# A change to a kernel

A Trainium2 kernel in Tile for eight cores. Each change is traced through the code before it is run; then its result is given, and at the end why.

## The inputs

From the reference program:

~~~python
D_MODEL = 2048
BATCH = 1
SEQ = 256
DEPTH = 1
POOL_WINDOWS = (2, 4, 8, 16)
POOL_GROUPS = 4
POOL_GROUP_DIM = D_MODEL // 16
POOL_WIDTH = POOL_GROUPS * POOL_GROUP_DIM
SB_HEAD_DIM = 128
SB_HEADS = D_MODEL // 256
SB_WIDTH = SB_HEADS * SB_HEAD_DIM
SB_BLOCK = 128
GLA_HEADS = 4
GLA_DK = D_MODEL // 16
GLA_DV = D_MODEL // 16
GLA_KEY_WIDTH = GLA_HEADS * GLA_DK
GLA_WIDTH = GLA_HEADS * GLA_DV
GLA_RANK = 16
GLA_TAU = 16.0
GLA_CHUNK = 64
N_BRANCH = 3
D_FF = ((8 * D_MODEL // 3 + 255) // 256) * 256
RMS_EPS = 1e-6
IN_WIDTHS = (POOL_WIDTH, SB_WIDTH, SB_WIDTH, SB_WIDTH,
             GLA_KEY_WIDTH, GLA_KEY_WIDTH, GLA_WIDTH, GLA_WIDTH, GLA_RANK,
             N_BRANCH * D_MODEL)
IN_COLS = POOL_WIDTH + 3 * SB_WIDTH + 2 * GLA_KEY_WIDTH + 2 * GLA_WIDTH + GLA_RANK + N_BRANCH * D_MODEL
kernel_name = "hybrid_pool_stickbreak_gla_gated"
_first_inputs = setup_float32
_narrow_inputs = setup_float32
~~~

The reference program's inputs, by name, type and shape, before any split over the cores:

~~~text
x: bfloat16 [1, 256, 2048]
c: bfloat16 [1, 2048]
w_ada: bfloat16 [1, 2048, 12288]
b_ada: bfloat16 [1, 12288]
g_norm1: bfloat16 [1, 2048]
w_in: bfloat16 [1, 2048, 11792]
w_pool: bfloat16 [1, 4, 128, 128]
pool_scale: bfloat16 [1, 4, 128]
sb_q_gain: bfloat16 [1, 128]
sb_k_gain: bfloat16 [1, 128]
gla_w_a2: bfloat16 [1, 16, 512]
gla_b_a2: bfloat16 [1, 512]
gla_out_gain: bfloat16 [1, 128]
w_br_pool: bfloat16 [1, 512, 2048]
w_br_sb: bfloat16 [1, 1024, 2048]
w_br_gla: bfloat16 [1, 512, 2048]
w_out: bfloat16 [1, 2048, 2048]
g_norm2: bfloat16 [1, 2048]
w_ff_gate: bfloat16 [1, 2048, 5632]
w_ff_up: bfloat16 [1, 2048, 5632]
w_ff_down: bfloat16 [1, 5632, 2048]
~~~

## The kernel

This version passes the check below. Parts that the changes do not touch are left out, as marked.

~~~python
import numpy as np
import ml_dtypes
from concourse import mybir, bass
BF = mybir.dt.bfloat16
F32 = mybir.dt.float32
U8 = mybir.dt.uint8
AF = mybir.ActivationFunctionType
OP = mybir.AluOpType
P = 128
D = 2048
KT = 16
FF = 704
EPS = 1e-6
LEVELS = (64, 32, 16, 8, 4, 2, 1)
RSP = float(P ** -0.5)
def input_shard_spec():
    return {}
def _consts():
    j = np.arange(P)[:, None]
    i = np.arange(P)[None, :]
    lower = (j > i).astype(np.uint8)
    upper = (j <= i).astype(np.uint8)
# ... lines 23 to 28 left out
    cst = np.concatenate([lower] + sums + [upper] + masks + [j == i], 1).astype(np.uint8)
# ... lines 30 to 41 left out
def kernel(tc, ins, outs):
# ... lines 43 to 48 left out
    par_d = nc.inline_tensor(par_np, name="par_tab")
    eye_d = nc.inline_tensor(np.eye(P, dtype=np.uint8), name="eye_tab")
    pid = nc.sync.partition_id()
    par = pid % 2
    pg = pid // 2
    vpid = nc.vector.partition_id()
    w_in = ins["w_in"][0]
    w_ada = ins["w_ada"][0]
    x = ins["x"][0]
    last = []
    def after(a, b):
        tc.add_manual_dep(a.ins, b.ins.name,
                          mybir.DependencyInfo(mybir.DependencyClass.Sync, mybir.DependencyReason.DATA), reason="order")
    def wload(dst, src, depth=3, gate=None):
        i_ = nc.sync.dma_start(out=dst, in_=src)
        if gate is not None:
            after(i_, gate)
        elif len(last) >= depth:
            after(i_, last[-depth])
        last.append(i_)
        return i_
    def kload(dst, src, parts=2, gate=None):
        v = src.rearrange("(k p) c -> p k c", p=P)
        n = dst.shape[1] // parts
        for h in range(parts):
            wload(dst[:, h * n:(h + 1) * n, :], v[:, h * n:(h + 1) * n, :], gate=gate if h == 0 else None)
    with tc.sbuf_pool(name="w", bufs=1) as wp, tc.sbuf_pool(name="s", bufs=1) as sp, \
            tc.psum_pool(name="ps", bufs=8) as pp:
        def ps(name, shape=None, dt=F32):
            return pp.tile(shape or [P, 512], dt, name=name, tag="p", bufs=8)
        def w8(name, n=256):
            return wp.tile([P, KT, n], BF, name=name, tag="w8", bufs=8)
        stg = sp.tile([P, P], BF, name="stg")
        nc.vector.memset(stg[:], 0.0)
        eye8 = sp.tile([P, P], U8, name="eye8")
        spid = nc.scalar.partition_id()
        nc.scalar.dma_start(out=eye8[:], in_=eye_d[:, :])
        nc.scalar.dma_start(out=stg[0:16, :], in_=ins["c"][0].rearrange("(k i) -> k i", i=P))
        bada = ins["b_ada"][0].rearrange("(j r c i) -> j r c i", j=6, r=8, c=2)
        nc.scalar.dma_start(out=stg[16:28, :], in_=bada[:, bass.ds(spid, 1)].rearrange("j r c i -> j (r c) i"))
        nc.scalar.dma_start(out=stg[28:30, :], in_=ins["g_norm1"][0, bass.ds(spid * 256, 256)].rearrange("(c i) -> c i", i=P))
        nc.scalar.dma_start(out=stg[30:32, :], in_=ins["g_norm2"][0, bass.ds(spid * 256, 256)].rearrange("(c i) -> c i", i=P))
        gpid = nc.gpsimd.partition_id()
        nc.gpsimd.dma_start(out=stg[32:33, :], in_=ins["sb_q_gain"][:, :])
        nc.gpsimd.dma_start(out=stg[33:34, :], in_=ins["sb_k_gain"][:, :])
        nc.gpsimd.dma_start(out=stg[34:35, :], in_=ins["pool_scale"][0, bass.ds(gpid // 2, 1), :])
        nc.gpsimd.dma_start(out=stg[35:36, :], in_=ins["gla_out_gain"][:, :])
        wa_own = sp.tile([P, 2, 16], BF, name="wa_own")
        nc.scalar.dma_start(out=wa_own[:], in_=w_in[bass.ds(spid * 256, 256), 5632:5648].rearrange("(c p) a -> p c a", p=P))
        xt = []
        for t in range(2):
            xt_ = sp.tile([P, D], BF, name=f"x{t}", tag=f"e{t}")
            wload(xt_[:], x[t * P:(t + 1) * P, :])
            xt.append(xt_)
        wada = {}
        def load_ada(j):
            wada[j] = w8(f"wada{j}")
            kload(wada[j][:], w_ada[:, bass.ds(pid * 256 + j * D, 256)])
        load_ada(1)
        load_ada(0)
        mod = sp.tile([P, 12], F32, name="mod")
        m1f = sp.tile([P, 20], F32, name="m1")
        m1 = m1f[:].bitcast(BF)
        m1rf = sp.tile([P, 8, 20], F32, name="m1r")
        m1r = m1rf[:].bitcast(BF)
        vs = sp.tile([P, 256], BF, name="vs")
        vr = sp.tile([P, 8, 256], BF, name="vr")
        ys = [sp.tile([P, 256], BF, name=f"ys{i}") for i in range(2)]
        yr = [sp.tile([P, 8, 256], BF, name=f"yr{i}") for i in range(2)]
        ms = [sp.tile([P, 2, P], BF, name=f"ms{t}") for t in range(2)]
        mr = [sp.tile([P, 8, 2, P], BF, name=f"mr{t}") for t in range(2)]
        XW = (130, 129)
        xsf = [sp.tile([P, XW[t]], F32, name=f"xs{t}") for t in range(2)]
        xs = [b[:].bitcast(BF) for b in xsf]
        xrf = [sp.tile([P, 8, XW[t]], F32, name=f"xr{t}") for t in range(2)]
        xr = [b[:].bitcast(BF) for b in xrf]
        os_ = [sp.tile([P, 256], BF, name=f"os{t}") for t in range(2)]
# ... lines 126 to 128 left out
        def load_blk(name, off, width=P):
            if width == 256:
                wblk[name] = w8(name)
                kload(wblk[name][:], w_in[:, bass.ds(off, width)])
            else:
                wblk[name] = wp.tile([P, KT, width], BF, name=f"w_{name}", tag="w4", bufs=6)
                kload(wblk[name][:], w_in[:, bass.ds(off, width)])
        wA = wp.tile([P, KT, 144], BF, name="wA")
        kload(wA[:, :, 0:P], w_in[:, bass.ds(pg * 128 + par * 1024 + 3584, P)])
        cst8 = sp.tile([P, 17 * P], U8, name="cst8")
        sb8 = sp.tile([P, 384], U8, name="sb8")
        pmat = sp.tile([P, 384], BF, name="pmat")
        parc = sp.tile([P, 2], F32, name="parc")
        wa2 = sp.tile([16, P], BF, name="wa2")
        ba2 = sp.tile([1, P], BF, name="ba2")
        wpool = sp.tile([P, P], BF, name="wpool")
        wload(cst8[:], cst_d[:, :])
        nc.sync.dma_start(out=wa2[:], in_=ins["gla_w_a2"][0][:, bass.ds(pg * 128, 128)])
        nc.sync.dma_start(out=ba2[:], in_=ins["gla_b_a2"][:, bass.ds(pg * 128, 128)])
        load_blk("B", pg * 128 + (1 - par) * 4096)
        nc.sync.dma_start(out=sb8[:], in_=sb_d[:, :])
        nc.sync.dma_start(out=wpool[:], in_=ins["w_pool"][0][bass.ds(pg, 1)].rearrange("g c d -> (g c) d"))
        load_blk("Q", pid * 128 + 512)
        nc.sync.dma_start(out=pmat[:], in_=pool_d[bass.ds(pg, 1)].rearrange("g s t -> (g s) t"))
        nc.sync.dma_start(out=parc[:], in_=par_d[bass.ds(pid, 1)].rearrange("g s t -> (g s) t"))
        load_blk("K", pid * 128 + 1536)
        load_blk("V", pid * 128 + 2560)
        load_blk("R", pg * 128 + 5120)
        xo = sp.tile([P, 2, 256], BF, name="xo")
# ... lines 158 to 169 left out
        wl = wp.tile([P, KT, 384], BF, name="wl")
# ... lines 171 to 180 left out
        for i in range(6):
            t_ = wp.tile([P, D], BF, name=f"wd{i}", tag="w4", bufs=6)
# ... lines 183 to 185 left out
        ident = sp.tile([P, P], F32, name="ident")
        identb = sp.tile([P, P], BF, name="identb")
        nc.vector.tensor_copy(out=identb[:], in_=eye8[:])
        nc.vector.tensor_copy(out=ident[:], in_=eye8[:])
        ones = sp.tile([P, P], BF, name="ones")
        nc.vector.memset(ones[:], 1.0)
        mhalf = sp.tile([P, 2], F32, name="mhalf")
        nc.vector.memset(mhalf[:], -0.5)
        pst = ps("pst", [P, P], BF)
        nc.tensor.transpose(pst[:], stg[:], identb[:])
        col = sp.tile([P, 40], F32, name="col")
        nc.vector.tensor_copy(out=col[:], in_=pst[:, 0:40])
        th = sp.tile([P, KT], F32, name="th")
        hc = sp.tile([P, KT], F32, name="hc")
        cT = sp.tile([P, KT], BF, name="cT")
        nc.scalar.activation(th[:], col[:, 0:16], AF.Tanh, scale=0.5)
        nc.vector.tensor_scalar(out=hc[:], in0=col[:, 0:16], scalar1=0.5, scalar2=None, op0=OP.mult)
        nc.vector.scalar_tensor_tensor(out=cT[:], in0=th[:], scalar=1.0, in1=hc[:], op0=OP.add, op1=OP.mult)
        BAD, G1, G2, QG, KG, PSC, OG = 16, 28, 30, 32, 33, 34, 35
        def rsqrt_mean(buf):
            nc.gpsimd.tensor_tensor(out=buf, in0=buf, in1=mhalf[:, 0:buf.shape[-1]], op=OP.pow)
        def ada(j):
            for c in range(2):
                pm = ps("pm")
                for k in range(KT):
                    nc.tensor.matmul(pm[:, 0:1], wada[j][:, k, c * P:(c + 1) * P], cT[:, k:k + 1],
                                     start=(k == 0), stop=(k == KT - 1))
                i = 2 * j + c
                nc.vector.tensor_tensor(out=mod[:, i:i + 1], in0=pm[:, 0:1], in1=col[:, BAD + i:BAD + i + 1], op=OP.add)
        shared = [m1rf[:], vr[:]] + [b[:] for b in yr + mr + xrf]
        with tc.collective(replica_groups=[list(range(8))], shared_outs=shared, sems=14) as cc:
            sems = list(cc.sems)
            def bcast(dst, src, repeat=None, rearrange=None):
                s = sems.pop()
                inc = cc.remote_dma_broadcast_einops(dst, src, remote_sem=s, repeat=repeat, rearrange=rearrange)
                cc.wait_inc(s, inc, acquire=[dst])
            ss = sp.tile([P, 2, 2], F32, name="ss")
            xns = [sp.tile([P, D], BF, name=f"xn{t}", tag=f"e{2 + t}") for t in range(2)]
            rs1 = sp.tile([P, 2], F32, name="rs1")
            xnT = sp.tile([P, KT, 256], BF, name="xnT")
# ... lines 226 to 233 left out
            for t in range(2):
                nc.vector.tensor_scalar(out=xns[t][:], in0=xt[t][:], scalar1=rs1[:, t:t + 1], scalar2=None, op0=OP.mult)
                for q in range(2):
                    pt = ps("ptx", [P, 8, P], BF)
# ... lines 238 to 246 left out
            nc.vector.scalar_tensor_tensor(out=m1f[:, 0:2], in0=mod[:, 2:4], scalar=1.0, in1=col[:, G1:G1 + 2], op0=OP.add, op1=OP.mult)
            nc.vector.tensor_copy(out=m1[:, 8:40], in_=wa_own[:].rearrange("p c a -> p (c a)"))
            ada(0)
            nc.vector.tensor_copy(out=m1f[:, 2:4], in_=mod[:, 0:2])
            bcast(m1rf[:], m1f[:], repeat="R p f -> S p R f")
            cst = sp.tile([P, 17 * P], BF, name="cst")
            nc.gpsimd.tensor_copy(out=cst[:, 0:9 * P], in_=cst8[:, 0:9 * P])
            nc.vector.tensor_copy(out=wA[:, :, P:144].rearrange("p (r c) a -> p r c a", c=2), in_=m1r[:, :, 8:40].rearrange("p r (c a) -> p r c a", c=2))
            hT = sp.tile([P, KT, 256], BF, name="hT")
            who = "DADDADDADDADDADP"
            for k in range(KT):
# ... lines 258 to 261 left out
                else:
                    e_ = nc.vector if who[k] == "D" else nc.gpsimd
                    e_.tensor_scalar(out=hT[:, k, :], in0=xnT[:, k, :], scalar1=sc, scalar2=sh, op0=OP.mult, op1=OP.add)
            nc.gpsimd.tensor_copy(out=cst[:, 9 * P:], in_=cst8[:, 9 * P:])
            sbm = sp.tile([P, 384], BF, name="sbm")
            nc.gpsimd.tensor_copy(out=sbm[:], in_=sb8[:])
            sbn = sp.tile([P, 384], F32, name="sbn")
            nc.gpsimd.tensor_scalar(out=sbn[:], in0=sbm[:], scalar1=-1.0, scalar2=30000.0, op0=OP.add, op1=OP.mult)
            def projT(name, c=0):
                p_ = ps("T" + name)
                for k in range(KT):
                    nc.tensor.matmul(p_[:, 0:256], wblk[name][:, k, c * P:(c + 1) * P], hT[:, k, :], start=(k == 0), stop=(k == KT - 1))
                return p_
            def projN(name):
                p_ = ps("N" + name)
                for t in range(2):
                    for k in range(KT):
                        nc.tensor.matmul(p_[:, t * P:(t + 1) * P], hT[:, k, t * P:(t + 1) * P], wblk[name][:, k, :], start=(k == 0), stop=(k == KT - 1))
                return p_
# ... lines 281 to 284 left out
            lo = sp.tile([P, 2, 16], BF, name="lo")
            for t in range(2):
                nc.vector.tensor_copy(out=lo[:, t, :], in_=pA[t][:, P:144])
            for t in range(2):
                nc.scalar.copy(out=vs[:, t * P:(t + 1) * P], in_=pA[t][:, 0:P])
            bcast(vr[:], vs[:], repeat="R p f -> S p R f")
            plo = ps("plo", [P, 256], BF)
            lowT = sp.tile([16, 256], BF, name="lowT")
# ... lines 293 to 298 left out
            qg = sp.tile([P, 256], BF, name="qg")
# ... lines 300 to 305 left out
            gn = sp.tile([P, 256], BF, name="gn")
            nc.scalar.activation(gn[:], pX[:, 0:256], AF.Softplus, scale=-1.0)
            pB = projT("B")
            kg = sp.tile([P, 256], BF, name="kg")
            nc.scalar.copy(out=kg[:], in_=pB[:, 0:256])
            E = sp.tile([P, 2, 8, P], BF, name="E", tag="e0")
            for t in range(2):
# ... lines 313 to 316 left out
            qe = sp.tile([P, 2, 8, P], BF, name="qe", tag="e1")
            ke = sp.tile([P, 2, 8, P], BF, name="ke", tag="e2")
            def bc(ap, n):
                return ap.unsqueeze(1).to_broadcast([P, n, P])
            q0, q1 = qg[:, 0:P], qg[:, P:256]
            k0, k1 = kg[:, 0:P], kg[:, P:256]
            nc.vector.tensor_tensor(out=ke[:, 0], in0=bc(k0, 8), in1=E[:, 0], op=OP.mult)
            nc.vector.tensor_tensor(out=qe[:, 0, 1:8], in0=bc(q0, 7), in1=E[:, 0, 1:8], op=OP.mult)
            nc.vector.tensor_tensor(out=qe[:, 1], in0=bc(q1, 8), in1=E[:, 1], op=OP.mult)
            nc.vector.tensor_tensor(out=ke[:, 1, 0:7], in0=bc(k1, 7), in1=E[:, 1, 0:7], op=OP.mult)
            ssq = sp.tile([P, 4], F32, name="ssq")
            sqj = sp.tile([P, P], BF, name="sqj")
            qkf = []
            def qk(name, b):
                p_ = projN(name)
                f_ = sp.tile([P, 256], F32, name=f"f{name}", tag="k1", bufs=2)
                qkf.append(f_)
                for t in range(2):
                    nc.scalar.activation(sqj[:], p_[:, t * P:(t + 1) * P], AF.Square, accum_out=ssq[:, 2 * b + t:2 * b + t + 1])
                nc.vector.tensor_copy(out=f_[:], in_=p_[:, 0:256])
                r_ = ssq[:, 2 * b:2 * b + 2]
                nc.gpsimd.tensor_scalar(out=r_, in0=r_, scalar1=1.0 / P, scalar2=EPS, op0=OP.mult, op1=OP.add)
                rsqrt_mean(r_)
            sm = sp.tile([P, 2, 8, P], BF, name="sm", tag="e0")
            def scores(t):
                o = 1 if t == 0 else 0
                for h in range(2):
                    pS = ps("pS")
                    for i in range(4):
                        l = 4 * h + i
                        dst = pS[:, i * P:(i + 1) * P]
                        if l < 7:
                            nc.tensor.matmul(dst, ke[:, t, o + l, :], qe[:, t, o + l, :], start=True, stop=True)
                        else:
                            nc.tensor.matmul(dst, kg[:, t * P:(t + 1) * P], qg[:, t * P:(t + 1) * P], start=True, stop=True)
                    nc.vector.tensor_tensor(out=sm[:, t, 4 * h:4 * h + 4, :].rearrange("p l i -> p (l i)"), in0=pS[:],
                                            in1=cst[:, (9 + 4 * h) * P:(13 + 4 * h) * P], op=OP.mult)
            qk("Q", 0)
            scores(0)
            qk("K", 1)
            scores(1)
            pS = ps("pSx")
            nc.tensor.matmul(pS[:, 0:P], ke[:, 0, 0, :], qe[:, 1, 7, :], start=True, stop=True)
            sx = sp.tile([P, P], BF, name="sx")
            nc.vector.tensor_copy(out=sx[:], in_=pS[:, 0:P])
            dg = sp.tile([P, 2, P], F32, name="dg", tag="k3")
            for t in range(2):
                nc.vector.tensor_scalar(out=dg[:, t, :], in0=ident[:], scalar1=ssq[:, t:t + 1], scalar2=None, op0=OP.mult)
            qgs = sp.tile([P, 1], F32, name="qgs")
            nc.vector.tensor_scalar(out=qgs[:], in0=col[:, QG:QG + 1], scalar1=RSP, scalar2=None, op0=OP.mult)
            qn = sp.tile([P, 256], F32, name="qn", tag="k2", bufs=2)
            kn = sp.tile([P, 256], F32, name="kn", tag="k2", bufs=2)
            pqT = ps("pqT")
            for t in range(2):
                nc.tensor.matmul(pqT[:, t * P:(t + 1) * P], qkf[0][:, t * P:(t + 1) * P], dg[:, t, :], start=True, stop=True)
            nc.vector.tensor_scalar(out=qn[:], in0=pqT[:, 0:256], scalar1=qgs[:], scalar2=None, op0=OP.mult)
            pkT = ps("pkT")
            for t in range(2):
                nc.tensor.transpose(pkT[:, t * P:(t + 1) * P], qkf[1][:, t * P:(t + 1) * P], ident[:])
            nc.vector.tensor_scalar(out=kn[:], in0=pkT[:, 0:256], scalar1=col[:, KG:KG + 1], scalar2=None, op0=OP.mult)
            pV = projN("V")
            vn = sp.tile([P, 256], BF, name="vn")
            nc.vector.tensor_copy(out=vn[:], in_=pV[:, 0:256])
            pZ = ps("pZ")
            nc.tensor.matmul(pZ[:, 0:256], kn[:, 0:P], qn[:], start=True, stop=True)
            nc.tensor.matmul(pZ[:, 256:384], kn[:, P:256], qn[:, P:256], start=True, stop=True)
            spz = sp.tile([P, 384], F32, name="spz", tag="m15", bufs=2)
            lb = sp.tile([P, 384], F32, name="lb", tag="m15", bufs=2)
            lkm = sp.tile([P, 384], BF, name="lkm")
            for b, (a0, a1) in enumerate(((0, 256), (256, 384))):
                nc.scalar.activation(spz[:, a0:a1], pZ[:, a0:a1], AF.Softplus, scale=ssq[:, 2 + b:3 + b])
            nc.vector.tensor_tensor(out=lkm[:], in0=spz[:], in1=sbm[:], op=OP.mult)
            for b, (a0, a1) in enumerate(((0, 256), (256, 384))):
                nc.vector.scalar_tensor_tensor(out=lb[:, a0:a1], in0=pZ[:, a0:a1], scalar=ssq[:, 2 + b:3 + b], in1=spz[:, a0:a1],
                                               op0=OP.mult, op1=OP.subtract)
            nc.vector.tensor_tensor(out=lb[:], in0=lb[:], in1=sbn[:], op=OP.add)
            ptu = ps("ptu", [P, 256], BF)
            for t in range(2):
                nc.tensor.transpose(ptu[:, t * P:(t + 1) * P], kg[:, t * P:(t + 1) * P], identb[:])
            un = sp.tile([P, 256], BF, name="un")
            nc.scalar.copy(out=un[:], in_=ptu[:])
            pA2 = ps("pA2")
            nc.tensor.matmul(pA2[:, 0:384], cst[:, 0:P], lkm[:], start=True, stop=False)
            nc.tensor.matmul(pA2[:, P:256], ones[:], lkm[:, 256:384], start=False, stop=True)
            nc.vector.tensor_tensor(out=lb[:], in0=lb[:], in1=pA2[:, 0:384], op=OP.subtract)
            aw = sp.tile([P, 384], BF, name="aw")
            nc.scalar.activation(aw[:], lb[:], AF.Exp)
            vg = sp.tile([P, 1, 256], BF, name="vg")
            nc.vector.tensor_copy(out=vg[:], in_=vr[:, bass.ds(vpid // 2 * 2 + 1, 1), :])
# ... lines 406 to 413 left out
            sso = sp.tile([P, 2], F32, name="sso")
            for t in range(2):
                nc.scalar.activation(sqj[:], pO[:, t * P:(t + 1) * P], AF.Square, scale=RSP, accum_out=sso[:, t:t + 1])
            nc.gpsimd.tensor_scalar(out=sso[:], in0=sso[:], scalar1=1.0 / P, scalar2=EPS, op0=OP.mult, op1=OP.add)
            rsqrt_mean(sso[:])
            pR = projN("R")
            thr = sp.tile([P, 256], F32, name="thr", tag="k2", bufs=2)
            nc.scalar.activation(thr[:], pR[:, 0:256], AF.Tanh, scale=0.5)
            sr = sp.tile([P, 256], F32, name="sr", tag="k2", bufs=2)
            nc.vector.scalar_tensor_tensor(out=sr[:], in0=thr[:], scalar=1.0, in1=pR[:, 0:256], op0=OP.add, op1=OP.mult)
            yn = sp.tile([P, 256], BF, name="yn")
# ... lines 425 to 427 left out
            pY = ps("pY")
            nc.tensor.matmul(pY[:, 0:P], vn[:, 0:P], aw[:, 0:P], start=True, stop=True)
            nc.tensor.matmul(pY[:, P:256], vn[:, 0:P], aw[:, P:256], start=True, stop=False)
            nc.tensor.matmul(pY[:, P:256], vn[:, P:256], aw[:, 256:384], start=False, stop=True)
            nc.scalar.copy(out=ys[0][:], in_=pY[:, 0:256])
            bcast(yr[0][:], ys[0][:], repeat="R p f -> S p R f")
            pP = ps("pP")
            nc.tensor.matmul(pP[:, 0:256], un[:, 0:P], pmat[:, 0:256], start=True, stop=False)
            nc.tensor.matmul(pP[:, P:256], un[:, P:256], pmat[:, 256:384], start=False, stop=True)
            plT = sp.tile([P, 256], BF, name="plT")
            nc.scalar.copy(out=plT[:], in_=pP[:, 0:256])
            pP2 = ps("pP2")
            nc.tensor.matmul(pP2[:, 0:256], wpool[:], plT[:], start=True, stop=True)
            sc2 = sp.tile([P, 2], F32, name="sc2")
            nc.vector.tensor_tensor(out=sc2[:, 0:1], in0=col[:, PSC:PSC + 1], in1=parc[:, 0:1], op=OP.mult)
            nc.vector.tensor_tensor(out=sc2[:, 1:2], in0=col[:, OG:OG + 1], in1=parc[:, 1:2], op=OP.mult)
            yp = sp.tile([P, 256], F32, name="yp", tag="k3")
            nc.vector.tensor_scalar(out=yp[:], in0=pP2[:, 0:256], scalar1=sc2[:, 0:1], scalar2=None, op0=OP.mult)
# ... lines 446 to 450 left out
            gt_ = sp.tile([P, D], BF, name="gt", tag="e2")
# ... lines 452 to 460 left out
            xx = sp.tile([P, 4, 256], F32, name="xx", tag="e0")
            xoT, x1T = xx[:, 0:2], xx[:, 2:4]
            nc.vector.tensor_copy(out=xoT, in_=pto[:])
            def br(t):
                tok = slice(t * P, (t + 1) * P)
                for c in range(2):
# ... lines 467 to 473 left out
                    mg = sp.tile([P, 3, P], F32, name="mg", tag="m15", bufs=2)
# ... lines 475 to 479 left out
            late = sp.tile([P, 2048], F32, name="late", tag="xnT")
            x1n = late[:, 768:1280].rearrange("p (t c) -> p t c", t=2)
            ga2b = late[:, 1280:1536]
            v2 = sp.tile([P, 2], F32, name="v2")
            gah = sp.tile([P, 2], F32, name="gah")
            fs = [sp.tile([P, 2, 8, P], BF, name=f"fs{t}", tag=f"e{1 + 2 * t}") for t in range(2)]
            def wo(t):
# ... lines 487 to 497 left out
                sx2 = sp.tile([P, 2, P], BF, name="sx2", bufs=2)
# ... lines 499 to 513 left out
            def col_bcast(dst, src):
                cb = sp.tile([P, P], F32, name="cb", bufs=2)
                nc.vector.tensor_copy(out=cb[:], in_=src.to_broadcast([P, P]))
                pc = ps("pc")
                nc.tensor.matmul(pc[:, 0:P], cb[:], ident[:], start=True, stop=True)
                nc.vector.tensor_copy(out=dst, in_=pc[:, 0:P])
            shc = sp.tile([P, 2, 6], F32, name="shc")
            act = [late[:, t * 384:(t + 1) * 384].bitcast(BF).rearrange("p (m t) -> p m t", m=6) for t in range(2)]
            rsb = [late[:, 1536 + t * P:1664 + t * P] for t in range(2)]
            AW = (P + 1, P)
            def rs2(t):
                s8 = sp.tile([P, 1], F32, name="s8", bufs=2)
                nc.vector.reduce_sum(out=s8[:], in_=xrf[t][:, :, AW[t]:AW[t] + 1].rearrange("p r o -> p (r o)"), axis=mybir.AxisListType.X)
                nc.gpsimd.tensor_scalar(out=s8[:], in0=s8[:], scalar1=1.0 / D, scalar2=EPS, op0=OP.mult, op1=OP.add)
                rsqrt_mean(s8[:])
                col_bcast(rsb[t], s8[:])
            def ffmm(t, lhs):
                p_ = ps("pf")
                for k in range(KT):
                    r, c = divmod(k, 2)
                    nc.tensor.matmul(p_[:, 0:AW[t]], lhs(k), xr[t][:, r, c * AW[t]:(c + 1) * AW[t]], start=(k == 0), stop=(k == KT - 1))
                return p_
            SLt = sp.tile([P, 2048], F32, name="SLt", tag="hT")
            SL = [SLt[:, t * 768:(t + 1) * 768].rearrange("p (m t) -> p m t", m=6) for t in range(2)]
            def gate(t, j):
                if j < 4:
                    p_ = ffmm(t, lambda k: wg[j // 2][:, k, (j % 2) * P:(j % 2) * P + P])
                else:
                    p_ = ffmm(t, lambda k: wl[:, k, (j - 4) * P:(j - 4) * P + P])
                n = 64 if j == 5 else P
                if t == 0:
                    nc.vector.tensor_copy(out=shc[:, 0, j:j + 1], in_=p_[:, P:P + 1])
                tg = sp.tile([P, P], F32, name="tg", bufs=3)
                nc.vector.tensor_tensor(out=tg[0:n], in0=p_[0:n, 0:P], in1=rsb[t][0:n, :], op=OP.mult)
                nc.scalar.activation(SL[t][64:P, j, :], tg[0:64], AF.Silu, bias=shc[0:64, 0, j:j + 1])
                if n == P:
                    nc.scalar.activation(SL[t][0:64, j + 1, :], tg[64:P], AF.Silu, bias=shc[64:P, 0, j:j + 1])
                return p_
            def up(t, m, p_=None):
                a0 = 64 if m == 0 else 0
                if m == 1:
                    p_ = ffmm(t, lambda k: wl[:, k, 256:384])
                elif m > 1:
                    p_ = ffmm(t, lambda k: wu[(m - 2) // 2][:, k, (m % 2) * P:(m % 2) * P + P])
                if t == 0 and m:
                    nc.vector.tensor_copy(out=shc[:, 1, m:m + 1], in_=p_[:, P:P + 1])
                sh = shc[a0:P, 1, m:m + 1] if m else shc[a0:P, 0, 5:6]
                tu = sp.tile([P, P], F32, name="tu", bufs=3)
                nc.vector.tensor_tensor(out=tu[a0:P], in0=p_[a0:P, 0:P], in1=rsb[t][a0:P, :], op=OP.mult)
                def fuse():
                    nc.vector.scalar_tensor_tensor(out=act[t][0:P - a0, m, :], in0=tu[a0:P], scalar=sh, in1=SL[t][a0:P, m, :], op0=OP.add, op1=OP.mult)
                return fuse
            def gu(t, hook=None):
                gate(t, 4)
                f0 = up(t, 0, gate(t, 5))
                f1 = up(t, 1)
                gate(t, 0)
                f0()
                gate(t, 1)
                f1()
                if hook:
                    hook()
                f2 = up(t, 2)
                gate(t, 2)
                f2()
                f3 = up(t, 3)
                gate(t, 3)
                f3()
                up(t, 4)()
                up(t, 5)()
            def down(t, c):
                for q in range(2):
                    pd = ps("pd")
                    for i in range(4):
                        s = 4 * q + i
                        for m in range(6):
                            kk = P if m else 64
                            nc.tensor.matmul(pd[:, i * P:(i + 1) * P], wd[m][0:kk, s * 256 + c * P:s * 256 + c * P + P], act[t][0:kk, m, :],
                                             start=(m == 0), stop=(m == 5))
                    dst = fs[t][:, c, 4 * q:4 * q + 4, :].rearrange("p s t -> p (s t)")
                    if q:
                        nc.scalar.copy(out=dst, in_=pd[:])
                    else:
                        nc.vector.tensor_copy(out=dst, in_=pd[:])
                bcast(fr[t][:, c], fs[t][:, c], rearrange="R p S c -> S p R c")
            def fin(t):
                tok = slice(t * P, (t + 1) * P)
                pf = ps("pfin")
                for c in range(2):
                    for r in range(8):
                        nc.tensor.matmul(pf[:, c * P:(c + 1) * P], fr[t][:, c, r, :], identb[:], start=(r == 0), stop=(r == 7))
                tmp = sp.tile([P, 256], F32, name="tmp", tag="k1", bufs=2)
                nc.vector.tensor_tensor(out=tmp[:], in0=pf[:, 0:256], in1=ga2b, op=OP.mult)
                nc.vector.tensor_tensor(out=os_[t][:], in0=tmp[:], in1=x1n[:, t, :], op=OP.add)
                bcast(or_[t], os_[t][:], repeat="R p f -> S p R f")
                nc.sync.dma_start(out=out[tok, :], in_=or_[t].rearrange("p r c -> p (r c)"))
            def resid():
                for t in range(2):
                    pt = ps("px1")
                    for c in range(2):
                        nc.tensor.transpose(pt[:, c * P:(c + 1) * P], x1T[:, c, t * P:(t + 1) * P], ident[:])
                    nc.vector.tensor_copy(out=x1n[:, t, :], in_=pt[:, 0:256])
            rs2(0)
            gu(0, lambda: rs2(1))
            gu(1, resid)
            ada(5)
            for c in range(2):
                col_bcast(ga2b[:, c * P:(c + 1) * P], mod[:, 10 + c:11 + c])
            down(0, 0)
            down(0, 1)
# ... lines 624 to 627 left out
~~~

## The check

Each version is built for the chip and then run in the instruction-level simulator with its race detector on. The run must end, and the outputs must be finite and agree with the reference within bounds. A version can fail by a data race, a semaphore race, a deadlock, NaN or inf, wrong values, a read of memory that it has not written, or a refusal by the build. The simulator fills memory that was never written with NaN and refuses most reads of bytes that still belong to an earlier tile. Tile gives a tile its slot at its first write; tiles of one tag take their slots in the order in which the code first writes them, while other ready work may be reordered; a deadlock over slots is found when the kernel is built.

## Change 1, to the kernel above

~~~diff
--- before.py
+++ after.py
@@ -84,22 +84,28 @@
         spid = nc.scalar.partition_id()
         nc.scalar.dma_start(out=eye8[:], in_=eye_d[:, :])
         nc.scalar.dma_start(out=stg[0:16, :], in_=ins["c"][0].rearrange("(k i) -> k i", i=P))
-        bada = ins["b_ada"][0].rearrange("(j r c i) -> j r c i", j=6, r=8, c=2)
-        nc.scalar.dma_start(out=stg[16:28, :], in_=bada[:, bass.ds(spid, 1)].rearrange("j r c i -> j (r c) i"))
-        nc.scalar.dma_start(out=stg[28:30, :], in_=ins["g_norm1"][0, bass.ds(spid * 256, 256)].rearrange("(c i) -> c i", i=P))
-        nc.scalar.dma_start(out=stg[30:32, :], in_=ins["g_norm2"][0, bass.ds(spid * 256, 256)].rearrange("(c i) -> c i", i=P))
+        wa_own = sp.tile([P, 2, 16], BF, name="wa_own")
+        nc.scalar.dma_start(out=wa_own[:], in_=w_in[bass.ds(spid * 256, 256), 5632:5648].rearrange("(c p) a -> p c a", p=P))
+        dmy = sp.tile([P, 1], F32, name="dmy")
+        dmo = sp.tile([P, 1], F32, name="dmo")
+        nc.vector.memset(dmy[:], 0.0)
+        def preload(f):
+            nc.scalar.activation(dmo[:], dmy[:], f)
+        preload(AF.Tanh)
         gpid = nc.gpsimd.partition_id()
         nc.gpsimd.dma_start(out=stg[32:33, :], in_=ins["sb_q_gain"][:, :])
         nc.gpsimd.dma_start(out=stg[33:34, :], in_=ins["sb_k_gain"][:, :])
         nc.gpsimd.dma_start(out=stg[34:35, :], in_=ins["pool_scale"][0, bass.ds(gpid // 2, 1), :])
         nc.gpsimd.dma_start(out=stg[35:36, :], in_=ins["gla_out_gain"][:, :])
-        wa_own = sp.tile([P, 2, 16], BF, name="wa_own")
-        nc.scalar.dma_start(out=wa_own[:], in_=w_in[bass.ds(spid * 256, 256), 5632:5648].rearrange("(c p) a -> p c a", p=P))
         xt = []
         for t in range(2):
             xt_ = sp.tile([P, D], BF, name=f"x{t}", tag=f"e{t}")
             wload(xt_[:], x[t * P:(t + 1) * P, :])
             xt.append(xt_)
+        bada = ins["b_ada"][0].rearrange("(j r c i) -> j r c i", j=6, r=8, c=2)
+        nc.sync.dma_start(out=stg[16:28, :], in_=bada[:, bass.ds(pid, 1)].rearrange("j r c i -> j (r c) i"))
+        nc.sync.dma_start(out=stg[28:30, :], in_=ins["g_norm1"][0, bass.ds(pid * 256, 256)].rearrange("(c i) -> c i", i=P))
+        nc.sync.dma_start(out=stg[30:32, :], in_=ins["g_norm2"][0, bass.ds(pid * 256, 256)].rearrange("(c i) -> c i", i=P))
         wada = {}
         def load_ada(j):
             wada[j] = w8(f"wada{j}")
@@ -145,12 +151,13 @@
         wload(cst8[:], cst_d[:, :])
         nc.sync.dma_start(out=wa2[:], in_=ins["gla_w_a2"][0][:, bass.ds(pg * 128, 128)])
         nc.sync.dma_start(out=ba2[:], in_=ins["gla_b_a2"][:, bass.ds(pg * 128, 128)])
+        nc.sync.dma_start(out=parc[:], in_=par_d[bass.ds(pid, 1)].rearrange("g s t -> (g s) t"))
+        gB = len(last)
         load_blk("B", pg * 128 + (1 - par) * 4096)
+        load_blk("Q", pid * 128 + 512)
         nc.sync.dma_start(out=sb8[:], in_=sb_d[:, :])
         nc.sync.dma_start(out=wpool[:], in_=ins["w_pool"][0][bass.ds(pg, 1)].rearrange("g c d -> (g c) d"))
-        load_blk("Q", pid * 128 + 512)
         nc.sync.dma_start(out=pmat[:], in_=pool_d[bass.ds(pg, 1)].rearrange("g s t -> (g s) t"))
-        nc.sync.dma_start(out=parc[:], in_=par_d[bass.ds(pid, 1)].rearrange("g s t -> (g s) t"))
         load_blk("K", pid * 128 + 1536)
         load_blk("V", pid * 128 + 2560)
         load_blk("R", pg * 128 + 5120)
@@ -191,17 +198,20 @@
         nc.vector.memset(ones[:], 1.0)
         mhalf = sp.tile([P, 2], F32, name="mhalf")
         nc.vector.memset(mhalf[:], -0.5)
-        pst = ps("pst", [P, P], BF)
-        nc.tensor.transpose(pst[:], stg[:], identb[:])
         col = sp.tile([P, 40], F32, name="col")
-        nc.vector.tensor_copy(out=col[:], in_=pst[:, 0:40])
         th = sp.tile([P, KT], F32, name="th")
         hc = sp.tile([P, KT], F32, name="hc")
         cT = sp.tile([P, KT], BF, name="cT")
-        nc.scalar.activation(th[:], col[:, 0:16], AF.Tanh, scale=0.5)
-        nc.vector.tensor_scalar(out=hc[:], in0=col[:, 0:16], scalar1=0.5, scalar2=None, op0=OP.mult)
-        nc.vector.scalar_tensor_tensor(out=cT[:], in0=th[:], scalar=1.0, in1=hc[:], op0=OP.add, op1=OP.mult)
+        qgs = sp.tile([P, 1], F32, name="qgs")
         BAD, G1, G2, QG, KG, PSC, OG = 16, 28, 30, 32, 33, 34, 35
+        def small():
+            pst = ps("pst", [P, P], BF)
+            nc.tensor.transpose(pst[:], stg[:], identb[:])
+            nc.vector.tensor_copy(out=col[:], in_=pst[:, 0:40])
+            nc.scalar.activation(th[:], col[:, 0:16], AF.Tanh, scale=0.5)
+            nc.vector.tensor_scalar(out=hc[:], in0=col[:, 0:16], scalar1=0.5, scalar2=None, op0=OP.mult)
+            nc.vector.scalar_tensor_tensor(out=cT[:], in0=th[:], scalar=1.0, in1=hc[:], op0=OP.add, op1=OP.mult)
+            nc.vector.tensor_scalar(out=qgs[:], in0=col[:, QG:QG + 1], scalar1=RSP, scalar2=None, op0=OP.mult)
         def rsqrt_mean(buf):
             nc.gpsimd.tensor_tensor(out=buf, in0=buf, in1=mhalf[:, 0:buf.shape[-1]], op=OP.pow)
         def ada(j):
@@ -233,6 +243,8 @@
                 rsqrt_mean(r_)
             for t in range(2):
                 nc.vector.tensor_scalar(out=xns[t][:], in0=xt[t][:], scalar1=rs1[:, t:t + 1], scalar2=None, op0=OP.mult)
+            small()
+            for t in range(2):
                 for q in range(2):
                     pt = ps("ptx", [P, 8, P], BF)
                     for i in range(8):
@@ -247,10 +259,9 @@
             nc.vector.scalar_tensor_tensor(out=m1f[:, 0:2], in0=mod[:, 2:4], scalar=1.0, in1=col[:, G1:G1 + 2], op0=OP.add, op1=OP.mult)
             nc.vector.tensor_copy(out=m1[:, 8:40], in_=wa_own[:].rearrange("p c a -> p (c a)"))
             ada(0)
-            nc.vector.tensor_copy(out=m1f[:, 2:4], in_=mod[:, 0:2])
+            m1w = nc.vector.tensor_copy(out=m1f[:, 2:4], in_=mod[:, 0:2])
+            after(last[gB], m1w)
             bcast(m1rf[:], m1f[:], repeat="R p f -> S p R f")
-            cst = sp.tile([P, 17 * P], BF, name="cst")
-            nc.gpsimd.tensor_copy(out=cst[:, 0:9 * P], in_=cst8[:, 0:9 * P])
             nc.vector.tensor_copy(out=wA[:, :, P:144].rearrange("p (r c) a -> p r c a", c=2), in_=m1r[:, :, 8:40].rearrange("p r (c a) -> p r c a", c=2))
             hT = sp.tile([P, KT, 256], BF, name="hT")
             who = "DADDADDADDADDADP"
@@ -262,11 +273,9 @@
                 else:
                     e_ = nc.vector if who[k] == "D" else nc.gpsimd
                     e_.tensor_scalar(out=hT[:, k, :], in0=xnT[:, k, :], scalar1=sc, scalar2=sh, op0=OP.mult, op1=OP.add)
-            nc.gpsimd.tensor_copy(out=cst[:, 9 * P:], in_=cst8[:, 9 * P:])
-            sbm = sp.tile([P, 384], BF, name="sbm")
-            nc.gpsimd.tensor_copy(out=sbm[:], in_=sb8[:])
-            sbn = sp.tile([P, 384], F32, name="sbn")
-            nc.gpsimd.tensor_scalar(out=sbn[:], in0=sbm[:], scalar1=-1.0, scalar2=30000.0, op0=OP.add, op1=OP.mult)
+            cst = sp.tile([P, 17 * P], BF, name="cst")
+            nc.gpsimd.tensor_copy(out=cst[:, 0:9 * P], in_=cst8[:, 0:9 * P])
+            preload(AF.Softplus)
             def projT(name, c=0):
                 p_ = ps("T" + name)
                 for k in range(KT):
@@ -288,6 +297,11 @@
             for t in range(2):
                 nc.scalar.copy(out=vs[:, t * P:(t + 1) * P], in_=pA[t][:, 0:P])
             bcast(vr[:], vs[:], repeat="R p f -> S p R f")
+            nc.gpsimd.tensor_copy(out=cst[:, 9 * P:], in_=cst8[:, 9 * P:])
+            sbm = sp.tile([P, 384], BF, name="sbm")
+            nc.gpsimd.tensor_copy(out=sbm[:], in_=sb8[:])
+            sbn = sp.tile([P, 384], F32, name="sbn")
+            nc.gpsimd.tensor_scalar(out=sbn[:], in0=sbm[:], scalar1=-1.0, scalar2=30000.0, op0=OP.add, op1=OP.mult)
             plo = ps("plo", [P, 256], BF)
             lowT = sp.tile([16, 256], BF, name="lowT")
             for t in range(2):
@@ -305,6 +319,7 @@
                 nc.tensor.matmul(o, ones[0:1, :], ba2[:], start=False, stop=True)
             gn = sp.tile([P, 256], BF, name="gn")
             nc.scalar.activation(gn[:], pX[:, 0:256], AF.Softplus, scale=-1.0)
+            preload(AF.Exp)
             pB = projT("B")
             kg = sp.tile([P, 256], BF, name="kg")
             nc.scalar.copy(out=kg[:], in_=pB[:, 0:256])
@@ -320,20 +335,13 @@
                 return ap.unsqueeze(1).to_broadcast([P, n, P])
             q0, q1 = qg[:, 0:P], qg[:, P:256]
             k0, k1 = kg[:, 0:P], kg[:, P:256]
-            nc.vector.tensor_tensor(out=ke[:, 0], in0=bc(k0, 8), in1=E[:, 0], op=OP.mult)
-            nc.vector.tensor_tensor(out=qe[:, 0, 1:8], in0=bc(q0, 7), in1=E[:, 0, 1:8], op=OP.mult)
-            nc.vector.tensor_tensor(out=qe[:, 1], in0=bc(q1, 8), in1=E[:, 1], op=OP.mult)
-            nc.vector.tensor_tensor(out=ke[:, 1, 0:7], in0=bc(k1, 7), in1=E[:, 1, 0:7], op=OP.mult)
             ssq = sp.tile([P, 4], F32, name="ssq")
             sqj = sp.tile([P, P], BF, name="sqj")
-            qkf = []
-            def qk(name, b):
-                p_ = projN(name)
-                f_ = sp.tile([P, 256], F32, name=f"f{name}", tag="k1", bufs=2)
-                qkf.append(f_)
+            sqk = [sp.tile([P, 256], F32, name=f"f{b}", tag="k1", bufs=2) for b in range(2)]
+            def qk_norm(p_, b):
                 for t in range(2):
                     nc.scalar.activation(sqj[:], p_[:, t * P:(t + 1) * P], AF.Square, accum_out=ssq[:, 2 * b + t:2 * b + t + 1])
-                nc.vector.tensor_copy(out=f_[:], in_=p_[:, 0:256])
+                nc.vector.tensor_copy(out=sqk[b][:], in_=p_[:, 0:256])
                 r_ = ssq[:, 2 * b:2 * b + 2]
                 nc.gpsimd.tensor_scalar(out=r_, in0=r_, scalar1=1.0 / P, scalar2=EPS, op0=OP.mult, op1=OP.add)
                 rsqrt_mean(r_)
@@ -351,58 +359,51 @@
                             nc.tensor.matmul(dst, kg[:, t * P:(t + 1) * P], qg[:, t * P:(t + 1) * P], start=True, stop=True)
                     nc.vector.tensor_tensor(out=sm[:, t, 4 * h:4 * h + 4, :].rearrange("p l i -> p (l i)"), in0=pS[:],
                                             in1=cst[:, (9 + 4 * h) * P:(13 + 4 * h) * P], op=OP.mult)
-            qk("Q", 0)
+            nc.vector.tensor_tensor(out=ke[:, 0], in0=bc(k0, 8), in1=E[:, 0], op=OP.mult)
+            nc.vector.tensor_tensor(out=qe[:, 0, 1:8], in0=bc(q0, 7), in1=E[:, 0, 1:8], op=OP.mult)
+            pQ = projN("Q")
+            qk_norm(pQ, 0)
+            preload(AF.Softplus)
+            nc.vector.tensor_tensor(out=qe[:, 1], in0=bc(q1, 8), in1=E[:, 1], op=OP.mult)
+            nc.vector.tensor_tensor(out=ke[:, 1, 0:7], in0=bc(k1, 7), in1=E[:, 1, 0:7], op=OP.mult)
+            dg = sp.tile([P, 2, P], F32, name="dg", tag="k3")
+            for t in range(2):
+                nc.vector.tensor_scalar(out=dg[:, t, :], in0=ident[:], scalar1=ssq[:, t:t + 1], scalar2=None, op0=OP.mult)
             scores(0)
-            qk("K", 1)
+            pqT = ps("pqT")
+            for t in range(2):
+                nc.tensor.matmul(pqT[:, t * P:(t + 1) * P], sqk[0][:, t * P:(t + 1) * P], dg[:, t, :], start=True, stop=True)
+            qn = sp.tile([P, 256], F32, name="qn", tag="k2", bufs=2)
+            kn = sp.tile([P, 256], F32, name="kn", tag="k2", bufs=2)
+            nc.vector.tensor_scalar(out=qn[:], in0=pqT[:, 0:256], scalar1=qgs[:], scalar2=None, op0=OP.mult)
+            pK = projN("K")
+            qk_norm(pK, 1)
             scores(1)
+            pkT = ps("pkT")
+            for t in range(2):
+                nc.tensor.transpose(pkT[:, t * P:(t + 1) * P], sqk[1][:, t * P:(t + 1) * P], ident[:])
+            nc.vector.tensor_scalar(out=kn[:], in0=pkT[:, 0:256], scalar1=col[:, KG:KG + 1], scalar2=None, op0=OP.mult)
             pS = ps("pSx")
             nc.tensor.matmul(pS[:, 0:P], ke[:, 0, 0, :], qe[:, 1, 7, :], start=True, stop=True)
+            ptu = ps("ptu", [P, 256], BF)
+            for t in range(2):
+                nc.tensor.transpose(ptu[:, t * P:(t + 1) * P], kg[:, t * P:(t + 1) * P], identb[:])
             sx = sp.tile([P, P], BF, name="sx")
             nc.vector.tensor_copy(out=sx[:], in_=pS[:, 0:P])
-            dg = sp.tile([P, 2, P], F32, name="dg", tag="k3")
-            for t in range(2):
-                nc.vector.tensor_scalar(out=dg[:, t, :], in0=ident[:], scalar1=ssq[:, t:t + 1], scalar2=None, op0=OP.mult)
-            qgs = sp.tile([P, 1], F32, name="qgs")
-            nc.vector.tensor_scalar(out=qgs[:], in0=col[:, QG:QG + 1], scalar1=RSP, scalar2=None, op0=OP.mult)
-            qn = sp.tile([P, 256], F32, name="qn", tag="k2", bufs=2)
-            kn = sp.tile([P, 256], F32, name="kn", tag="k2", bufs=2)
-            pqT = ps("pqT")
-            for t in range(2):
-                nc.tensor.matmul(pqT[:, t * P:(t + 1) * P], qkf[0][:, t * P:(t + 1) * P], dg[:, t, :], start=True, stop=True)
-            nc.vector.tensor_scalar(out=qn[:], in0=pqT[:, 0:256], scalar1=qgs[:], scalar2=None, op0=OP.mult)
-            pkT = ps("pkT")
-            for t in range(2):
-                nc.tensor.transpose(pkT[:, t * P:(t + 1) * P], qkf[1][:, t * P:(t + 1) * P], ident[:])
-            nc.vector.tensor_scalar(out=kn[:], in0=pkT[:, 0:256], scalar1=col[:, KG:KG + 1], scalar2=None, op0=OP.mult)
-            pV = projN("V")
-            vn = sp.tile([P, 256], BF, name="vn")
-            nc.vector.tensor_copy(out=vn[:], in_=pV[:, 0:256])
+            vg = sp.tile([P, 1, 256], BF, name="vg")
+            nc.vector.tensor_copy(out=vg[:], in_=vr[:, bass.ds(vpid // 2 * 2 + 1, 1), :])
             pZ = ps("pZ")
             nc.tensor.matmul(pZ[:, 0:256], kn[:, 0:P], qn[:], start=True, stop=True)
             nc.tensor.matmul(pZ[:, 256:384], kn[:, P:256], qn[:, P:256], start=True, stop=True)
             spz = sp.tile([P, 384], F32, name="spz", tag="m15", bufs=2)
             lb = sp.tile([P, 384], F32, name="lb", tag="m15", bufs=2)
             lkm = sp.tile([P, 384], BF, name="lkm")
-            for b, (a0, a1) in enumerate(((0, 256), (256, 384))):
+            blocks = ((0, 0, 256), (1, 256, 384))
+            for b, a0, a1 in blocks:
                 nc.scalar.activation(spz[:, a0:a1], pZ[:, a0:a1], AF.Softplus, scale=ssq[:, 2 + b:3 + b])
-            nc.vector.tensor_tensor(out=lkm[:], in0=spz[:], in1=sbm[:], op=OP.mult)
-            for b, (a0, a1) in enumerate(((0, 256), (256, 384))):
-                nc.vector.scalar_tensor_tensor(out=lb[:, a0:a1], in0=pZ[:, a0:a1], scalar=ssq[:, 2 + b:3 + b], in1=spz[:, a0:a1],
-                                               op0=OP.mult, op1=OP.subtract)
-            nc.vector.tensor_tensor(out=lb[:], in0=lb[:], in1=sbn[:], op=OP.add)
-            ptu = ps("ptu", [P, 256], BF)
-            for t in range(2):
-                nc.tensor.transpose(ptu[:, t * P:(t + 1) * P], kg[:, t * P:(t + 1) * P], identb[:])
+            preload(AF.Exp)
             un = sp.tile([P, 256], BF, name="un")
             nc.scalar.copy(out=un[:], in_=ptu[:])
-            pA2 = ps("pA2")
-            nc.tensor.matmul(pA2[:, 0:384], cst[:, 0:P], lkm[:], start=True, stop=False)
-            nc.tensor.matmul(pA2[:, P:256], ones[:], lkm[:, 256:384], start=False, stop=True)
-            nc.vector.tensor_tensor(out=lb[:], in0=lb[:], in1=pA2[:, 0:384], op=OP.subtract)
-            aw = sp.tile([P, 384], BF, name="aw")
-            nc.scalar.activation(aw[:], lb[:], AF.Exp)
-            vg = sp.tile([P, 1, 256], BF, name="vg")
-            nc.vector.tensor_copy(out=vg[:], in_=vr[:, bass.ds(vpid // 2 * 2 + 1, 1), :])
             pO = ps("pO")
             for t in range(2):
                 dst = pO[:, t * P:(t + 1) * P]
@@ -416,6 +417,38 @@
                 nc.scalar.activation(sqj[:], pO[:, t * P:(t + 1) * P], AF.Square, scale=RSP, accum_out=sso[:, t:t + 1])
             nc.gpsimd.tensor_scalar(out=sso[:], in0=sso[:], scalar1=1.0 / P, scalar2=EPS, op0=OP.mult, op1=OP.add)
             rsqrt_mean(sso[:])
+            pV = projN("V")
+            nc.vector.tensor_tensor(out=lkm[:], in0=spz[:], in1=sbm[:], op=OP.mult)
+            for b, a0, a1 in blocks:
+                nc.vector.scalar_tensor_tensor(out=lb[:, a0:a1], in0=pZ[:, a0:a1], scalar=ssq[:, 2 + b:3 + b], in1=spz[:, a0:a1],
+                                               op0=OP.mult, op1=OP.subtract)
+            nc.vector.tensor_tensor(out=lb[:], in0=lb[:], in1=sbn[:], op=OP.add)
+            pA2 = ps("pA2")
+            nc.tensor.matmul(pA2[:, 0:384], cst[:, 0:P], lkm[:], start=True, stop=False)
+            nc.tensor.matmul(pA2[:, P:256], ones[:], lkm[:, 256:384], start=False, stop=True)
+            nc.vector.tensor_tensor(out=lb[:], in0=lb[:], in1=pA2[:, 0:384], op=OP.subtract)
+            aw = sp.tile([P, 384], BF, name="aw")
+            nc.scalar.activation(aw[:], lb[:], AF.Exp)
+            vn = sp.tile([P, 256], BF, name="vn")
+            nc.vector.tensor_copy(out=vn[:], in_=pV[:, 0:256])
+            pP = ps("pP")
+            nc.tensor.matmul(pP[:, 0:256], un[:, 0:P], pmat[:, 0:256], start=True, stop=False)
+            nc.tensor.matmul(pP[:, P:256], un[:, P:256], pmat[:, 256:384], start=False, stop=True)
+            plT = sp.tile([P, 256], BF, name="plT")
+            nc.scalar.copy(out=plT[:], in_=pP[:, 0:256])
+            pP2 = ps("pP2")
+            sc2 = sp.tile([P, 2], F32, name="sc2")
+            nc.vector.tensor_tensor(out=sc2[:, 0:1], in0=col[:, PSC:PSC + 1], in1=parc[:, 0:1], op=OP.mult)
+            nc.vector.tensor_tensor(out=sc2[:, 1:2], in0=col[:, OG:OG + 1], in1=parc[:, 1:2], op=OP.mult)
+            pY = ps("pY")
+            nc.tensor.matmul(pY[:, 0:P], vn[:, 0:P], aw[:, 0:P], start=True, stop=True)
+            nc.tensor.matmul(pY[:, P:256], vn[:, 0:P], aw[:, P:256], start=True, stop=False)
+            nc.tensor.matmul(pY[:, P:256], vn[:, P:256], aw[:, 256:384], start=False, stop=True)
+            nc.vector.tensor_copy(out=ys[0][:], in_=pY[:, 0:256])
+            bcast(yr[0][:], ys[0][:], repeat="R p f -> S p R f")
+            nc.tensor.matmul(pP2[:, 0:256], wpool[:], plT[:], start=True, stop=True)
+            yp = sp.tile([P, 256], F32, name="yp", tag="k3")
+            nc.vector.tensor_scalar(out=yp[:], in0=pP2[:, 0:256], scalar1=sc2[:, 0:1], scalar2=None, op0=OP.mult)
             pR = projN("R")
             thr = sp.tile([P, 256], F32, name="thr", tag="k2", bufs=2)
             nc.scalar.activation(thr[:], pR[:, 0:256], AF.Tanh, scale=0.5)
@@ -425,24 +458,6 @@
             for t in range(2):
                 ts_ = slice(t * P, (t + 1) * P)
                 nc.vector.scalar_tensor_tensor(out=yn[:, ts_], in0=pO[:, ts_], scalar=sso[:, t:t + 1], in1=sr[:, ts_], op0=OP.mult, op1=OP.mult)
-            pY = ps("pY")
-            nc.tensor.matmul(pY[:, 0:P], vn[:, 0:P], aw[:, 0:P], start=True, stop=True)
-            nc.tensor.matmul(pY[:, P:256], vn[:, 0:P], aw[:, P:256], start=True, stop=False)
-            nc.tensor.matmul(pY[:, P:256], vn[:, P:256], aw[:, 256:384], start=False, stop=True)
-            nc.scalar.copy(out=ys[0][:], in_=pY[:, 0:256])
-            bcast(yr[0][:], ys[0][:], repeat="R p f -> S p R f")
-            pP = ps("pP")
-            nc.tensor.matmul(pP[:, 0:256], un[:, 0:P], pmat[:, 0:256], start=True, stop=False)
-            nc.tensor.matmul(pP[:, P:256], un[:, P:256], pmat[:, 256:384], start=False, stop=True)
-            plT = sp.tile([P, 256], BF, name="plT")
-            nc.scalar.copy(out=plT[:], in_=pP[:, 0:256])
-            pP2 = ps("pP2")
-            nc.tensor.matmul(pP2[:, 0:256], wpool[:], plT[:], start=True, stop=True)
-            sc2 = sp.tile([P, 2], F32, name="sc2")
-            nc.vector.tensor_tensor(out=sc2[:, 0:1], in0=col[:, PSC:PSC + 1], in1=parc[:, 0:1], op=OP.mult)
-            nc.vector.tensor_tensor(out=sc2[:, 1:2], in0=col[:, OG:OG + 1], in1=parc[:, 1:2], op=OP.mult)
-            yp = sp.tile([P, 256], F32, name="yp", tag="k3")
-            nc.vector.tensor_scalar(out=yp[:], in0=pP2[:, 0:256], scalar1=sc2[:, 0:1], scalar2=None, op0=OP.mult)
             pyT = ps("pyT", [P, 256], BF)
             for t in range(2):
                 nc.tensor.transpose(pyT[:, t * P:(t + 1) * P], yn[:, t * P:(t + 1) * P], identb[:])
@@ -558,29 +573,11 @@
                 if t == 0 and m:
                     nc.vector.tensor_copy(out=shc[:, 1, m:m + 1], in_=p_[:, P:P + 1])
                 sh = shc[a0:P, 1, m:m + 1] if m else shc[a0:P, 0, 5:6]
-                tu = sp.tile([P, P], F32, name="tu", bufs=3)
+                tu = sp.tile([P, P], F32, name="tu", bufs=5)
                 nc.vector.tensor_tensor(out=tu[a0:P], in0=p_[a0:P, 0:P], in1=rsb[t][a0:P, :], op=OP.mult)
                 def fuse():
                     nc.vector.scalar_tensor_tensor(out=act[t][0:P - a0, m, :], in0=tu[a0:P], scalar=sh, in1=SL[t][a0:P, m, :], op0=OP.add, op1=OP.mult)
                 return fuse
-            def gu(t, hook=None):
-                gate(t, 4)
-                f0 = up(t, 0, gate(t, 5))
-                f1 = up(t, 1)
-                gate(t, 0)
-                f0()
-                gate(t, 1)
-                f1()
-                if hook:
-                    hook()
-                f2 = up(t, 2)
-                gate(t, 2)
-                f2()
-                f3 = up(t, 3)
-                gate(t, 3)
-                f3()
-                up(t, 4)()
-                up(t, 5)()
             def down(t, c):
                 for q in range(2):
                     pd = ps("pd")
@@ -614,9 +611,28 @@
                         nc.tensor.transpose(pt[:, c * P:(c + 1) * P], x1T[:, c, t * P:(t + 1) * P], ident[:])
                     nc.vector.tensor_copy(out=x1n[:, t, :], in_=pt[:, 0:256])
             rs2(0)
-            gu(0, lambda: rs2(1))
-            gu(1, resid)
+            gate(0, 4)
+            f0 = [up(0, 0, gate(0, 5))]
+            rs2(1)
+            gate(1, 4)
+            f0.append(up(1, 0, gate(1, 5)))
+            f1 = [up(t, 1) for t in range(2)]
+            for t in range(2):
+                gate(t, 0)
+                f0[t]()
+            for t in range(2):
+                gate(t, 1)
+                f1[t]()
+            resid()
+            for m in (2, 3):
+                f2 = [up(t, m) for t in range(2)]
+                for t in range(2):
+                    gate(t, m)
+                    f2[t]()
             ada(5)
+            for m in (4, 5):
+                for t in range(2):
+                    up(t, m)()
             for c in range(2):
                 col_bcast(ga2b[:, c * P:(c + 1) * P], mod[:, 10 + c:11 + c])
             down(0, 0)
@@ -625,3 +641,13 @@
             fin(0)
             down(1, 1)
             fin(1)
+        kinds = {"InstMatmult", "InstActivation", "InstTensorTensor", "InstTensorScalarPtr", "InstTensorCopy", "InstTensorReduce",
+                 "InstRemoteDMABroadcastHostgenTriggerAnt"}
+        prev = {}
+        for i_ in list(nc.cur_bb.bb.instructions):
+            if type(i_).__name__ not in kinds:
+                continue
+            e_ = i_.engine
+            if e_ in prev:
+                tc.add_manual_dep(i_, prev[e_], mybir.DependencyInfo(mybir.DependencyClass.NoSync, mybir.DependencyReason.DATA), reason="order")
+            prev[e_] = i_.name
~~~

### Trace

1. The diff in order.
   - Three `stg` loads move from the scalar to the sync queue. `wa_own` moves up. `dmy`/`dmo` and `preload` are new.
   - `parc` and `Q` load earlier; `gB` records an index into `last`.
   - The column setup becomes `small()`, called after the `xns` writes; `qgs` joins it.
   - `m1w` is named, with `after(last[gB], m1w)`. The `cst`, `sbm`, `sbn` conversions move later on gpsimd.
   - The Q/K section, scores, `vg`, `ptu`, pV, pA2, pP and pY are reordered (tags p, e0, e1, e2, k1, k2, k3, m15). The `ys[0]` copy goes from scalar to vector.
   - `gu` is dissolved and its two token tiles are interleaved; `tu` has 5 buffers; `ada(5)` moves up.
   - A final loop adds NoSync edges along each engine.

2. `stg` and `small()`. `nc.vector.memset(stg[:], 0.0)` covers all 128 rows. Rows 0:16 come from scalar, 16:28, 28:30 and 30:32 now from sync, and 32:36 from gpsimd. The sync loads use `pid`, taken by `nc.sync.partition_id()`, so the register belongs to that engine. `bada` is 6 by 1 by 2 rows after the slice, which is 12. The transpose in `small()` is traced after every load. `col`, `th`, `hc`, `cT` and `qgs` are allocated outside and written within. Is `col` read before the call? The printed readers are `ada`, the `m1f` product, `kn` and `sc2`, all later; lines 226-233 are left out, with the visible tail being `rsqrt_mean(r_)`. The printed readers all follow the writer.

3. `preload`. The vector engine writes `dmy` before any activation reads it, and Tile sees that dependency. `dmo` is written repeatedly by ScalarE and read by nobody. Inputs are zero: tanh is 0, softplus is ln 2, exp is 1, all finite. Operands are [128,1] F32 in SBUF, legal for ScalarE. The Trainium skill's page on ScalarE activation LUTs says a load precedes each function that needs another table set, so these calls alter time and not values.

4. The forward edge. In `wload`, `after(i_, last[-depth])` makes the first argument wait on the second. So `after(last[gB], m1w)` makes the first half of B wait for an instruction traced much later. Can `m1w` need anything behind B? It copies `mod[:, 0:2]`, from `ada(0)`, which reads `wada[0]`, `cT` and `col`. `wada[1]` and `wada[0]` are loaded by `load_ada(1)` and `load_ada(0)` before wA and B. `cT` and `col` come from `stg` and `eye8`, also earlier. The x loads are first in `last`. gpsimd work before `m1w` includes the `stg` loads and the printed `rsqrt_mean`; the `cst` conversion was traced after it even before. `gB = len(last)` is taken just before `load_blk("B")`, so the index exists and names B's first half. Later loads chain through `last[-3]`, hence behind B, and none of them feeds `m1w`. No cycle in the printed lines.

5. Moved conversions. `sb8` now loads after B and Q; `sbm` and `sbn` are made after the `vr` broadcast. That broadcast needs wA, hT and pA, not `sb8`. `cst[:, 0:9P]` is filled after hT; its late half comes after the broadcast, before `scores(0)` reads blocks from 9 on. `sbm` and `sbn` are first read after pV. Each reader follows its writer in the trace.

6. Slot tags in the attention part. e0 holds x0, E, sm, xx. `sm` is first written in `scores(0)`. The four products that read E are `ke[:,0]`, `qe[:,0,1:8]`, `qe[:,1]`, `ke[:,1,0:7]`; all now precede `scores(0)`, two after `qk_norm(pQ, 0)`. So E can be released.
   - k1: f0 and f1 occupy two buffers, and `tmp` comes much later.
   - k2: qn, kn, then thr, sr after pZ has read the first two.
   - k3: `dg` is read by pqT, then `yp` is written after pP2.
   - m15: spz and lb are finished by `aw`, before `mg`.

7. Is `ssq` ready? `qk_norm(pQ,0)` accumulates columns 0:2 on ScalarE, gpsimd raises them to -0.5, then `dg` reads them. K uses columns 2:4, read by softplus and lb after `qk_norm(pK,1)`. The `sqk` order is Q then K, as in the matmul with `sqk[0]` and the transpose of `sqk[1]`.

8. PSUM. Eight one-bank slots. Around the longest stretch the live tiles are pZ until lb, pO until yn, pV until vn, pA2, pP, pY, pP2, pR. pZ's last reader is traced before pA2 is first written and pA2's before pP, so at most five are live in code order. pP2 gets its slot at its first matmul, after pY. Groups in pY and pP keep their former column order and flags: the second matmul of pY starts over columns 128:256 while 0:128 is complete, and the clear affects bits only, as the Trainium skill's page on PSUM states.

9. `vg` earlier. It reads `vr`, which the broadcast acquires for. Would blocking the vector engine here block a peer's send? Every core sends `vs`, written by ScalarE, earlier in the same program, so sends precede this wait. Broadcasts still pop in the order m1r, vr, yr0, so semaphores pair alike on all cores. The vector copy into `ys[0]` is PSUM to SBUF, legal.

10. Feed-forward. Does each `fuse` have its SL rows? `gate(t,j)` writes rows 64:128 of column j and rows 0:64 of column j+1, with j=5 only the former. f0 needs 64:128 of column 0: `gate(t,0)` precedes. f1 needs column 1 from gates 0 and 1. Middle trip m=2 uses gates 1 and 2; m=3 uses 2 and 3. Last, m=4 uses 3 and 4, and m=5 uses 4 and 5. All are traced before.

11. `shc` is written only for t=0; does t=1 read it early? Every pair runs t=0 first, including `up(t, m)` in the list comprehension. `rsb[1]` is made by `rs2(1)` before `gate(1,4)`. Pending `tu` tiles peak at four (f0 twice, f1 twice), under 5; growth is 1 KiB per partition. `tg` releases within each gate.

12. `ada(5)` now precedes the last ups; `wada[5]` and its load are in omitted lines. `resid` writes x1n, read only by `fin`; `ga2b` is still written before `fin`.

13. Final loop: each listed instruction depends on its predecessor on the same engine, in trace order. Does that close a circle with slots? Trace order itself satisfies every compute dependency, and steps 6, 8 and 11 show that slots suffice in it; the only backward edge goes to a DMA (step 4). Added edges only restrict order, and same-engine NoSync edges need no semaphore; data dependencies are tracked separately.

14. Weighing: no printed line breaks a dependency, slot count or operand rule. The riskiest new relation is B waiting on `m1w` while vector and tensor order is frozen; it closes because `load_ada(1)` and `load_ada(0)` stand before `gB`. A slot deadlock would be the next suspicion, with omitted load lines leaving some doubt. The forecast is a pass.

Verdict before the run: it passes the check (chance of passing: 77 in 100).

### Result

The version passed the check.

## Why change 1 passed

A near version deadlocked:

~~~text
concourse.bass_interp.DeadlockException: Deadlock detected!
Tile tu_1359 (needed by I-1360, InstTensorTensor from kernel.py::577) is waiting for a slot of tag 'tu' (without tag= or offset=, a tile's tag is its name) of pool 's' (bufs=3); all of that tag's slots are held by tu_1268, tu_1320, tu_1340.
Tile pf_1479 (needed by I-1480, InstMatmult from kernel.py::549) is waiting for a slot of tag 'p' of pool 'ps' (bufs=8); all of that tag's slots are held by pf_1342, pf_1361, pf_1384, pf_1406, pf_1429, pf_1459, px1_1451, px1_1455.
If the tiles on a line above must be live at the same time, raise bufs= for their tag or give some of them another tag.
[cut]
~~~

From that version to this one:

~~~diff
--- before.py
+++ after.py
@@ -574,5 +574,5 @@
                     nc.vector.tensor_copy(out=shc[:, 1, m:m + 1], in_=p_[:, P:P + 1])
                 sh = shc[a0:P, 1, m:m + 1] if m else shc[a0:P, 0, 5:6]
-                tu = sp.tile([P, P], F32, name="tu", bufs=3)
+                tu = sp.tile([P, P], F32, name="tu", bufs=5)
                 nc.vector.tensor_tensor(out=tu[a0:P], in0=p_[a0:P, 0:P], in1=rsb[t][a0:P, :], op=OP.mult)
                 def fuse():
~~~

The interleaved feed-forward is where the near version broke. In code order `f0 = [up(0, 0, gate(0, 5))]`, `f0.append(up(1, 0, gate(1, 5)))` and `f1 = [up(t, 1) for t in range(2)]` write four `tu` tiles. The first reader that frees one, `f0[t]()`, comes only after `gate(t, 0)`. Four must therefore be live together. The `m in (2, 3)` trips need two, and the last trips one. `bufs=5` leaves one spare.

With `bufs=3`, the only differing line, the message shows the fourth tile `tu_1359` waiting while `tu_1268`, `tu_1320` and `tu_1340` hold every slot. Its writer runs on VectorE, as does the `fuse` that would free the oldest. The closing loop puts an edge from each VectorE instruction of the listed kinds to its predecessor, so no `fuse` can go ahead.

The `pf_1479` line likely follows from this: VectorE has stopped, so the matmul tiles it would read fill all eight slots. Rule: where one engine's fixed order holds both the writers of a tag's tiles and the instruction that first frees one, every tile of the tag that is written before that instruction needs its own slot; it comes from the code and the message. The near version gave no program.

On a chip. No chip run of this version is shown, and a pass in the simulator leaves that open.

The trace in hindsight. The forecast was right. Step 11 decided it: "peak at four (f0 twice, f1 twice), under 5" recounts as four, and its growth as two tiles of 512 bytes per partition, 1 KiB. Step 13 claims too much: "steps 6, 8 and 11 show that slots suffice" leaves the feed-forward `pf` and `px1` tiles uncounted; step 8 stops at the attention part. Step 4's reason is too loose in "Later loads chain through `last[-3]`, hence behind B": by that edge alone each `wload` waits for the one three before it, so the second half of Q waits for the held first half of B, but the first half of Q for the `cst8` load, and the loads outside `last` have no such edge. Its conclusion stands, since none of these loads feeds `m1w`. The final step ranked the `m1w` edge as riskiest, while the near run, with that same edge, failed on the `tu` count. The pass settles for the build and simulator the doubts of steps 2, 4 and 12, which rested partly on left-out lines.

To carry over. When two token tiles are interleaved and an edge loop freezes each engine's order, count the tiles of a tag written before the first instruction that frees one, and compare that count with `bufs`.
